# A change to a kernel

A Trainium2 kernel in Tile for eight cores. Each change is traced through the code before it is run; then its result is given, and at the end why.

## The inputs

From the reference program:

~~~python
D_MODEL = 2048
BATCH = 1
SEQ = 256
DEPTH = 1
MIX_WIDTH = D_MODEL
POOL_WIDTH = MIX_WIDTH // 2
POOL_WINDOWS = (2, 4, 8, 16)
POOL_GROUPS = len(POOL_WINDOWS)
POOL_GROUP_DIM = POOL_WIDTH // POOL_GROUPS
NSA_HEADS = 16
NSA_HEAD_DIM = (MIX_WIDTH - POOL_WIDTH) // NSA_HEADS
NSA_KV_GROUPS = 4
NSA_Q_PER_KV = NSA_HEADS // NSA_KV_GROUPS
KV_WIDTH = NSA_KV_GROUPS * NSA_HEAD_DIM
N_BRANCH = 3
CMP_BLOCK = 32
CMP_STRIDE = 16
CMP_HIDDEN = 256
SEL_BLOCK = 64
N_SEL = 8
WINDOW = 512
Q_BLOCK = 128
FORCE_SCORE = 1e4
IN_SPLITS = (POOL_WIDTH, NSA_HEADS * NSA_HEAD_DIM) + (KV_WIDTH,) * 6 + (NSA_HEADS * N_BRANCH,)
IN_WIDTH = sum(IN_SPLITS)
REL_BUCKETS = 32
REL_MAX_DIST = 128
PEER_HEADS = 8
PEER_N_KEYS = 128
PEER_N_EXPERTS = PEER_N_KEYS * PEER_N_KEYS
PEER_QUERY_DIM = 256
PEER_TOPK = 16
PEER_CHUNK = 128
PLE_DIM = 256
RMS_EPS = 1e-6
NEG_INF = -1e30
kernel_name = 'hybrid_pool_nsa_peer_block'
~~~

The reference program's inputs, by name, type and shape, before any split over the cores:

~~~text
x: bfloat16 [1, 256, 2048]
p: bfloat16 [1, 1, 256, 256]
rel_bias: bfloat16 [32, 16]
mix_norm_w: bfloat16 [1, 2048]
w_in: bfloat16 [1, 2048, 3632]
q_norm_w: bfloat16 [1, 64]
k_norm_w: bfloat16 [1, 64]
cmp_k_pos: bfloat16 [1, 32, 64]
cmp_k_w1: bfloat16 [1, 2048, 256]
cmp_k_b1: bfloat16 [1, 256]
cmp_k_w2: bfloat16 [1, 256, 64]
cmp_v_pos: bfloat16 [1, 32, 64]
cmp_v_w1: bfloat16 [1, 2048, 256]
cmp_v_b1: bfloat16 [1, 256]
cmp_v_w2: bfloat16 [1, 256, 64]
pool_w: bfloat16 [1, 4, 256, 256]
pool_scale: bfloat16 [1, 1024]
w_out: bfloat16 [1, 2048, 2048]
ffn_norm_w: bfloat16 [1, 2048]
peer_w_q: bfloat16 [1, 2048, 2048]
peer_sub_keys: bfloat16 [1, 8, 2, 128, 128]
peer_u: bfloat16 [1, 16384, 2048]
peer_v: bfloat16 [1, 16384, 2048]
ple_norm_w: bfloat16 [1, 2048]
ple_w_gate: bfloat16 [1, 2048, 2048]
ple_w_proj: bfloat16 [1, 256, 2048]
~~~

## The kernel

This version passes the check below.

~~~python
import math
import numpy as np
import concourse.bass as bass
import concourse.tile as tile
from concourse import mybir
BF = mybir.dt.bfloat16
F16 = mybir.dt.float16
F32 = mybir.dt.float32
U32 = mybir.dt.uint32
U16 = mybir.dt.uint16
ALU = mybir.AluOpType
ACTF = mybir.ActivationFunctionType
AX = mybir.AxisListType
G8 = [list(range(8))]
C8 = ("core_a", "core_b", "hbm")
EPS = 1e-6
FS = 1.0 / 16
PS = 1.0 / 64
def input_shard_spec():
    return {
        "rel_bias": (None, C8),
        "pool_w": (None, ("core_a", "core_b"), None, "hbm"),
        "pool_scale": (None, C8),
        "w_out": (None, None, C8),
        "cmp_k_pos": (None, "hbm", None),
        "cmp_v_pos": (None, "hbm", None),
        "cmp_k_w1": (None, "hbm", None),
        "cmp_v_w1": (None, "hbm", None),
        "peer_w_q": (None, None, C8),
        "peer_sub_keys": (None, C8, None, None, None),
        "peer_u": (None, C8, None),
        "peer_v": (None, C8, None),
        "ple_w_gate": (None, None, C8),
        "ple_w_proj": (None, None, C8),
    }
def _consts():
    idn = np.eye(128, dtype=np.float32)
    flip = idn[::-1].copy()
    sel = np.zeros((128, 2, 64), np.float32)
    for a in range(2):
        for n in range(64):
            sel[2 * n + a, a, n] = 1.0
    m = np.arange(512)
    rel = 256 - m
    r = np.maximum(rel, 0)
    logr = np.log(np.maximum(r, 1).astype(np.float32) / 16).astype(np.float32)
    large = 16 + (logr / np.float32(math.log(8.0)) * 16).astype(np.int32)
    bk = np.where(r < 16, r, np.minimum(large, 31))
    oh = np.zeros((33, 512), np.float32)
    for j in range(512):
        oh[bk[j] if rel[j] >= 0 else 32, j] = 1.0
    band = np.zeros((4, 256, 256), np.float32)
    for g, w in enumerate((2, 4, 8, 16)):
        for t in range(256):
            lo = max(t + 1 - w, 0)
            band[g, lo : t + 1, t] = 1.0 / (t + 1 - lo)
            band[g, t, t] -= 1.0
    return idn, flip, sel, oh, band
def kernel(tc, ins, outs):
    body(tc, ins, outs)
def body(tc, ins, outs, tap=None):
    nc = tc.nc
    if tap is None:
        tap = lambda name, ap: None
    out = outs[0][0]
    class Seq:
        def __init__(self, eng):
            self._eng = eng
        def __getattr__(self, name):
            f = getattr(self._eng, name)
            def call(*a, **k):
                r = f(*a, **k)
                tc.keep_in_program_order(r)
                return r
            return call
    V, S, T, P, Q = Seq(nc.vector), Seq(nc.scalar), Seq(nc.tensor), Seq(nc.gpsimd), Seq(nc.sync)
    idn, flip, sel, oh, band = _consts()
    import ml_dtypes
    bf = ml_dtypes.bfloat16
    iota = np.broadcast_to(np.arange(128, dtype=np.float32), (128, 128))
    u16 = lambda a, dt: np.ascontiguousarray(a.astype(dt)).view(np.uint16)
    c_all = nc.inline_tensor(
        np.concatenate(
            [
                u16(idn, bf),
                u16(flip, bf),
                u16(idn, np.float16),
                u16(np.ones((128, 128)), np.float16),
                u16(iota, np.float16),
                u16(sel.reshape(128, 128), np.float16),
            ],
            1,
        ),
        name="c_all",
    )
    c_id = nc.inline_tensor(idn.astype(bf), name="c_id")
    c_oh = nc.inline_tensor(oh.astype(bf), name="c_oh")
    c_band = nc.inline_tensor(band.astype(np.float16), name="c_band")
    pid_s = nc.sync.partition_id()
    pid_v = nc.vector.partition_id()
    pid_a = nc.scalar.partition_id()
    grp_s = pid_s // 2
    grp_v = pid_v // 2
    grp_a = pid_a // 2
    half_v = pid_v % 2
    dq = Q
    def after(inst, other):
        tc.add_manual_dep(
            inst.ins,
            other.ins.name,
            mybir.DependencyInfo(mybir.DependencyClass.Sync, mybir.DependencyReason.DATA),
            reason="turns on the DMA engines",
        )
        return inst
    ctx = []
    def enter(cm):
        v = cm.__enter__()
        ctx.append(cm)
        return v
    k0 = enter(tc.sbuf_pool(name="k0", bufs=1))
    rg = enter(tc.sbuf_pool(name="rg", bufs=1))
    ps = enter(tc.psum_pool(name="ps", bufs=1))
    SL = 4096
    def acc(shape, dt=F32, name="acc"):
        return ps.tile(shape, dt, name=name, tag="acc", bufs=2)
    def pst(shape, dt=F32, name="put"):
        return ps.tile(shape, dt, name=name, tag="ut", bufs=2)
    def ptr(shape, dt, name="ptr"):
        return ps.tile(shape, dt, name=name, tag="tr", bufs=2)
    def psm(shape, dt=F32, name="psm"):
        return ps.tile(shape, dt, name=name, tag="sm", bufs=2)
    def kt(shape, dt, name, **kw):
        return k0.tile(shape, dt, name=name, **kw)
    def rt(shape, dt, name, off):
        return rg.tile(shape, dt, name=name, offset=off * SL)
    class Coll:
        def __init__(self, shared, n):
            self.cm = tc.collective(replica_groups=G8, shared_outs=shared, sems=n)
            self.cc = self.cm.__enter__()
            self.k = 0
        def send(self, dst, src, **kw):
            sem = self.cc.sems[self.k]
            self.k += 1
            inc = self.cc.remote_dma_broadcast_einops(dst, src, remote_sem=sem, **kw)
            self.cc.wait_inc(sem, inc, acquire=[dst])
        def gather2(self, dsts, srcs, whole):
            sem = self.cc.sems[self.k]
            self.k += 1
            incs = []
            def part(z):
                incs.append(
                    self.cc.remote_dma_broadcast_einops(
                        dsts[z], srcs[z], remote_sem=sem, repeat="R p f -> S p R f"
                    )
                )
                if len(incs) == len(dsts):
                    self.cc.wait_inc(sem, sum(incs), acquire=[whole])
            return part
        def gather(self, dst, src):
            self.send(dst, src, repeat="R p f -> S p R f")
        def alltoall(self, dst, src):
            self.send(dst, src, rearrange="R p S f -> S p R f")
        def close(self):
            self.cm.__exit__(None, None, None)
    x_nat = rt([128, 2, 2048], BF, "x_nat", 4)
    call = kt([128, 768], U16, "call")
    mixw_n = kt([16, 128], BF, "mixw_n")
    NP = 326
    w_in = rt([128, 16, NP], BF, "w_in", 8)
    w_us = rt([128, 16, 256], BF, "w_us", 2)
    w_in_d = ins["w_in"][0].rearrange("(k p) c -> p k c", p=128)
    rb = kt([33, 2], BF, "rb")
    c_ohs = kt([33, 512], BF, "c_ohs")
    aq = S
    wz = kt([128, 128], BF, "wz")
    identb = kt([128, 128], BF, "identb")
    V.memset(wz[:], 0.0)
    V.memset(rb[32:33, :], -1e30)
    tiny = kt([128, 1], F32, "tiny")
    tiny2 = kt([128, 1], F32, "tiny2")
    V.memset(tiny[:], 0.0)
    dq.dma_start(out=mixw_n[:], in_=ins["mix_norm_w"][0].rearrange("(k p) -> k p", p=128))
    dq.dma_start(out=identb[:], in_=c_id[:, :])
    for i in range(2):
        dq.dma_start(out=x_nat[:, i, :], in_=ins["x"][0, 128 * i : 128 * i + 128, :])
    S.activation(tiny2[:], tiny[:], ACTF.Square)
    for q in range(4):
        dq.dma_start(
            out=w_in[:, 4 * q : 4 * q + 4, :],
            in_=w_in_d[:, 4 * q : 4 * q + 4, bass.ds(pid_s * NP + 1024, NP)],
        )
    def load_us(q):
        return dq.dma_start(
            out=w_us[:, 8 * q : 8 * q + 8, :], in_=w_in_d[:, 8 * q : 8 * q + 8, bass.ds(grp_s * 256, 256)]
        )
    load_us(0)
    P.dma_start(out=rb[0:32, :], in_=ins["rel_bias"][:, :])
    P.dma_start(out=c_ohs[:], in_=c_oh[:, :])
    P.dma_start(out=call[:], in_=c_all[:, :])
    qkw = kt([64, 2], BF, "qkw")
    P.dma_start(out=qkw[:, 0:1], in_=ins["q_norm_w"][0].rearrange("(p o) -> p o", o=1))
    P.dma_start(out=qkw[:, 1:2], in_=ins["k_norm_w"][0].rearrange("(p o) -> p o", o=1))
    identb = identb[:]
    flipb = call[:, 128:256].bitcast(BF)
    ident, ones16, iota16 = (call[:, 128 * z : 128 * z + 128].bitcast(F16) for z in (2, 3, 4))
    selm = call[:, 640:768].bitcast(F16).rearrange("p (a n) -> p a n", a=2)
    pos_n = []
    for z, kv in enumerate(("k", "v")):
        pn = kt([16, 64], BF, "pos" + kv)
        P.dma_start(out=pn[:], in_=ins["cmp_%s_pos" % kv][0])
        pos_n.append(pn)
    b1t = []
    for z, kv in enumerate(("k", "v")):
        bt = kt([128, 2], BF, "b1" + kv)
        P.dma_start(out=bt[:], in_=ins["cmp_%s_b1" % kv][0].rearrange("(m p) -> p m", p=128))
        b1t.append(bt)
    w1 = []
    for z, kv in enumerate(("k", "v")):
        w1.append(rt([128, 8, 256], BF, "w1" + kv, 12 + z))
    def load_w1(z):
        return dq.dma_start(
            out=w1[z][:], in_=ins["cmp_%s_w1" % "kv"[z]][0].rearrange("(m p) c -> p m c", p=128)
        )
    xc = kt([128, 2, 256], BF, "xc")
    fw_b = kt([128, 2], BF, "fw_b")
    pw_b = kt([128, 2], BF, "pw_b")
    sk_nat = kt([128, 2, 128], BF, "sk_nat")
    u_d, v_d = ins["peer_u"][0], ins["peer_v"][0]
    un, uT, vt, vq = {}, {}, {}, {}
    def load_u(j):
        un[j] = kt([128, 2048], BF, "un%d" % j, tag="un", bufs=3)
        return dq.dma_start(out=un[j][:], in_=u_d[j * 128 : (j + 1) * 128, :])
    def load_v(j):
        vt[j] = rt([128, 2048], BF, "vt%d" % j, 16 + j if j < 6 else j - 6)
        vq[j] = dq.dma_start(out=vt[j][:], in_=v_d[j * 128 : (j + 1) * 128, :])
        if j >= 2:
            after(vq[j], vq[j - 2])
    PR = [rt([128, 8, NP], F16, "PR%d" % i, 16 + 2 * i) for i in range(2)]
    poR = kt([128, 8, 256], F16, "poR")
    atR = [kt([128, 8, 128], F16, "atR%d" % i) for i in range(2)]
    x1R = [kt([128, 8, 256], F16, "x1R%d" % i) for i in range(2)]
    ssR = [kt([128, 8, 1], F32, "ssR%d" % i) for i in range(2)]
    rm = [kt([128, 8, 48], F16, "rm%d" % i) for i in range(2)]
    Wr = [kt([128, 8, 256], F16, "Wr%d" % i) for i in range(2)]
    hR = rt([128, 8, 60], F16, "hR", 14)
    c1 = Coll([t[:] for t in PR + [hR, poR] + atR + x1R + ssR + rm + Wr], 16)
    mhalf = kt([128, 16], F32, "mhalf")
    V.memset(mhalf[:], -0.5)
    onesf = kt([128, 1], F32, "onesf")
    V.memset(onesf[:], 1.0)
    def rsqrt_mean(dst, ssq, n, scale, shape, name):
        t = kt(shape, F32, name + "_t")
        c2 = 1.0 / (scale * scale)
        V.tensor_scalar(out=t[:], in0=ssq, scalar1=c2 / n, scalar2=EPS * c2, op0=ALU.mult, op1=ALU.add)
        P.tensor_tensor(out=dst, in0=t[:], in1=mhalf[0 : shape[0], 0 : int(np.prod(shape[1:]))], op=ALU.pow)
    ssq0 = kt([128, 2], F32, "ssq0")
    junk = rt([128, 2048], BF, "junk", 0)
    rstd0 = kt([128, 2], F32, "rstd0")
    xT = rt([128, 16, 256], F16, "xT", 6)
    wp0 = acc([128, 512], F32, "warm")
    def warm(n):
        for z in range(n):
            T.matmul(wp0[:, 0:128], wz[:], wz[:], start=True, stop=True)
    warm(22)
    mwp = psm([128, 16], BF, name="mwp")
    T.transpose(mwp[:], mixw_n[:], identb[0:16, 0:16])
    warm(8)
    mixwf = kt([128, 16], F32, "mixwf")
    V.tensor_copy(mixwf[:], mwp[:])
    pr_own = kt([128, 2, NP], F16, "pr_own")
    pts = [pst([128, 4, 256], BF, "xTp0"), pst([128, 4, 256], BF, "xTp1")]
    pts += [ptr([128, 4, 256], BF, "xTp2"), ptr([128, 4, 256], BF, "xTp3")]
    for i in range(2):
        for k in range(16):
            T.transpose(
                pts[k // 4][:, k % 4, i * 128 : (i + 1) * 128], x_nat[:, i, k * 128 : (k + 1) * 128], identb
            )
        if i == 0:
            warm(10)
        S.activation(junk[:], x_nat[:, i, :], ACTF.Square, accum_out=ssq0[:, i : i + 1])
    for k in range(16):
        if k % 4 != 3:
            V.tensor_scalar_mul(xT[:, k, :], pts[k // 4][:, k % 4, :], mixwf[:, k : k + 1])
        else:
            S.activation(xT[:, k, :], pts[k // 4][:, k % 4, :], ACTF.Copy, scale=mixwf[:, k : k + 1])
    HW = NP // 2
    pps = [[acc([128, HW], name="prp") for i in range(2)], [psm([128, HW], name="prq") for i in range(2)]]
    def in_proj(c, lo, hi):
        for k in range(lo, hi):
            for i in range(2):
                T.matmul(
                    pps[c][i][:],
                    xT[:, k, i * 128 : (i + 1) * 128],
                    w_in[:, k, c * HW : (c + 1) * HW],
                    start=(k == 0),
                    stop=(k == 15),
                )
    for k in range(8):
        in_proj(0, k, k + 1)
        in_proj(1, k, k + 1)
    in_proj(0, 8, 12)
    rsqrt_mean(rstd0[:], ssq0[:], 2048, 1.0, [128, 2], "rstd0")
    in_proj(0, 12, 16)
    rtp = ptr([2, 512], F32, "rtp")
    T.matmul(rtp[:], rb[:], c_ohs[:], start=True, stop=True)
    in_proj(1, 8, 16)
    halves = [slice(c * HW, (c + 1) * HW) for c in range(2)]
    send = [
        c1.gather2([PR[i][:, :, cs] for cs in halves], [pr_own[:, i, cs] for cs in halves], PR[i][:]) for i in range(2)
    ]
    for c in range(2):
        own0 = V.tensor_scalar_mul(pr_own[:, 0, halves[c]], pps[c][0][:], rstd0[:, 0:1])
        own1 = S.activation(pr_own[:, 1, halves[c]], pps[c][1][:], ACTF.Copy, scale=rstd0[:, 1:2])
        for i in range(2):
            send[i](c)
        if c == 0:
            rts = kt([2, 512], BF, "rts")
            S.copy(rts[:], rtp[:])
            BR = kt([128, 2, 384], BF, "BR")
            for h in range(2):
                row = rts[h : h + 1, 1:2]
                aq.dma_start(
                    out=BR[:, h, :], in_=bass.AP(tensor=rts.tensor, offset=row.offset, ap=[row.ap[0], [1, 128], [1, 384]])
                )
    us = kt([128, 2, 256], F16, "us")
    ups = [pst([128, 256], name="ups") for i in range(2)]
    def in_us(lo, hi):
        for k in range(lo, hi):
            for i in range(2):
                T.matmul(
                    ups[i][:], xT[:, k, i * 128 : (i + 1) * 128], w_us[:, k, :], start=(k == 0), stop=(k == 15)
                )
    in_us(0, 8)
    S.activation(tiny2[:], tiny[:], ACTF.Gelu)
    qkwf = kt([64, 2], F32, "qkwf")
    V.tensor_scalar_mul(qkwf[:, 0:1], qkw[:, 0:1], 0.125)
    V.tensor_copy(qkwf[:, 1:2], qkw[:, 1:2])
    posT = []
    for kv in range(2):
        pp = psm([128, 8], name="posp")
        for a in range(2):
            T.matmul(pp[64 * a : 64 * a + 64, :], pos_n[kv][:], selm[0:16, a, 0:8], start=True, stop=True)
        pt = kt([128, 8], F32, "posT%d" % kv)
        V.tensor_copy(pt[:], pp[:])
        posT.append(pt)
    after(after(load_w1(0), own1), own0)
    load_w1(1)
    load_us(1)
    bandt = kt([128, 2, 256], F16, "bandt")
    dq.dma_start(out=bandt[:], in_=c_band[bass.ds(grp_s, 1), :, :].rearrange("o (k p) t -> p (o k) t", p=128))
    w2 = []
    for z, kv in enumerate(("k", "v")):
        w2t = kt([128, 2, 64], BF, "w2" + kv)
        P.dma_start(out=w2t[:], in_=ins["cmp_%s_w2" % kv][0].rearrange("(m p) c -> p m c", p=128))
        w2.append(w2t)
    poolw = kt([128, 2, 128], BF, "poolw")
    P.dma_start(out=poolw[:], in_=ins["pool_w"][0, 0].rearrange("(k p) c -> p k c", p=128))
    pscale_b = kt([128, 1], BF, "pscale_b")
    P.dma_start(out=pscale_b[:], in_=ins["pool_scale"][0].rearrange("(p o) -> p o", o=1))
    w_out_d = ins["w_out"][0].rearrange("(k p) c -> p k c", p=128)
    w_out = rt([128, 16, 256], BF, "w_out", 20)
    def load_rest(first):
        after(dq.dma_start(out=w_out[:, 0:8, :], in_=w_out_d[:, 0:8, :]), first)
        dq.dma_start(out=w_out[:, 8:16, :], in_=w_out_d[:, 8:16, :])
        dq.dma_start(out=xc[:], in_=ins["x"][0, :, bass.ds(pid_s * 256, 256)].rearrange("(i p) c -> p i c", p=128))
        dq.dma_start(out=fw_b[:], in_=ins["ffn_norm_w"][0, bass.ds(pid_s * 256, 256)].rearrange("(k p) -> p k", p=128))
        dq.dma_start(out=pw_b[:], in_=ins["ple_norm_w"][0, bass.ds(pid_s * 256, 256)].rearrange("(k p) -> p k", p=128))
        dq.dma_start(out=sk_nat[:], in_=ins["peer_sub_keys"][0, 0].rearrange("s k d -> k s d"))
    w_q = kt([128, 16, 256], BF, "w_q", tag="wsq", bufs=1)
    units = []
    for j in range(16):
        units += [(j, 0), (j, 1)]
    def fill_pe():
        j, hf = units.pop(0)
        if j not in un:
            load_u(j)
        if hf == 0:
            uT[j] = rt([128, 16, 128], BF, "uT%d" % j, j)
        up = pst([128, 8, 128], BF, "up")
        for k in range(8):
            T.transpose(up[:, k, :], un[j][:, (hf * 8 + k) * 128 : (hf * 8 + k + 1) * 128], identb)
        if hf == 1 and 2 <= j < 13 and j + 3 not in un:
            load_u(j + 3)
        def out(e):
            if e == "v":
                V.tensor_copy(uT[j][:, 8 * hf : 8 * hf + 8, :], up[:])
            else:
                S.copy(uT[j][:, 8 * hf : 8 * hf + 8, :], up[:])
        return out
    def fill(engines):
        for e in engines:
            if units:
                fill_pe()(e)
    qk = kt([128, 2, 4, 64], F16, "qk")
    kvs = kt([128, 2, 6, 64], F16, "kvs")
    gts = kt([128, 2, 6], F32, "gts")
    qkn = kt([128, 2, 4, 64], F16, "qkn")
    qkT = kt([64, 4, 256], F16, "qkT", tag="ti", bufs=1)
    gsg = kt([128, 2, 6], F32, "gsg")
    prf = [PR[i][:].rearrange("p r f -> p (r f)") for i in range(2)]
    def slices(i):
        V.tensor_copy(
            kvs[:, i], prf[i][:, 1024:2560].rearrange("p (j c) -> p j c", j=6)[:, :, bass.ds(grp_v * 64, 64)]
        )
        V.tensor_copy(qk[:, i, 0:2], prf[i][:, bass.ds(pid_v * 128, 128)].rearrange("p (h d) -> p h d", h=2))
        S.activation(gts[:, i], prf[i][:, bass.ds(pid_a * 6 + 2560, 6)], ACTF.Tanh, scale=0.5)
    rr = [kt([128, 4], F32, "rr%d" % i) for i in range(2)]
    def squares(i):
        sq = kt([128, 4, 64], F32, "sq", tag="td", bufs=2)
        V.tensor_copy(qk[:, i, 2:4], kvs[:, i, 2:6:2])
        if i == 0:
            V.tensor_mul(sq[:], qk[:, i], qk[:, i])
        else:
            S.activation(sq[:], qk[:, i], ACTF.Square)
        return sq
    def norms(i, sq):
        ss = kt([128, 4], F32, "ss", bufs=2)
        V.reduce_sum(ss[:], sq[:], axis=AX.X)
        rsqrt_mean(rr[i][:], ss[:], 64, 1.0, [128, 4], "qkr%d" % i)
    def qk_n(i):
        V.tensor_tensor(
            out=qkn[:, i], in0=qk[:, i], in1=rr[i][:].unsqueeze(2).to_broadcast([128, 4, 64]), op=ALU.mult
        )
    def qk_t(i, on_act):
        tp = ptr([64, 4, 128], F16, "qkTp")
        for j in range(4):
            T.transpose(tp[:, j, :], qkn[:, i, j, :], ident)
        if on_act:
            S.activation(qkT[:, 0:2, i * 128 : (i + 1) * 128], tp[:, 0:2, :], ACTF.Copy, scale=qkwf[:, 0:1])
        else:
            V.tensor_scalar_mul(qkT[:, 0:2, i * 128 : (i + 1) * 128], tp[:, 0:2, :], qkwf[:, 0:1])
        if on_act:
            S.activation(qkT[:, 2:4, i * 128 : (i + 1) * 128], tp[:, 2:4, :], ACTF.Copy, scale=qkwf[:, 1:2])
        else:
            V.tensor_scalar_mul(qkT[:, 2:4, i * 128 : (i + 1) * 128], tp[:, 2:4, :], qkwf[:, 1:2])
        V.tensor_scalar(out=gsg[:, i], in0=gts[:, i], scalar1=0.5, scalar2=0.5, op0=ALU.mult, op1=ALU.add)
    kcT = kt([64, 16], F16, "kcT")
    vcm = kt([16, 64], F16, "vcm")
    Fs = []
    def cmp_fold(kv):
        ep = ptr([128, 128], F32, "ep")
        for i in range(2):
            for a in range(2):
                T.matmul(
                    ep[64 * a : 64 * a + 64, 64 * i : 64 * i + 64], kvs[:, i, kv, :], selm[:, a, :], start=True, stop=True
                )
        F = kt([128, 8, 16], F16, "F%d" % kv)
        V.tensor_tensor(
            out=F[:, :, 0:15],
            in0=ep[:, bass.ds(half_v * 8, 120)].rearrange("p (j m) -> p m j", m=8),
            in1=posT[kv][:].unsqueeze(2).to_broadcast([128, 8, 15]),
            op=ALU.add,
        )
        Fs.append(F)
    hp = ptr([128, 2, 2, 16], F32, "hp")
    h_own = kt([128, 60], F16, "h_own")
    h_sum = kt([128, 60], F32, "h_sum")
    hT = kt([128, 2, 2, 15], F16, "hTc")
    def cmp_hidden(kv):
        for hh in range(2):
            for m in range(8):
                T.matmul(
                    hp[:, kv, hh, 0:15],
                    w1[kv][:, m, hh * 128 : (hh + 1) * 128],
                    Fs[kv][:, m, 0:15],
                    start=(m == 0),
                    stop=(m == 7),
                )
    def cmp_send():
        r = V.tensor_tensor(
            out=h_own[:].rearrange("p (z j) -> p z j", z=4),
            in0=hp[:].rearrange("p k h j -> p (k h) j")[:, :, 0:15],
            in1=b1h[:].unsqueeze(2).to_broadcast([128, 4, 15]),
            op=ALU.add,
        )
        c1.gather(hR[:], h_own[:])
        load_rest(r)
        load_u(0)
        load_u(1)
    def cmp_gelu():
        hRf = hR[:].rearrange("p r f -> p (r f)")
        V.tensor_tensor(
            out=h_sum[:], in0=hRf[:, bass.ds(grp_v * 120, 60)], in1=hRf[:, bass.ds(grp_v * 120 + 60, 60)], op=ALU.add
        )
        S.activation(hT[:].rearrange("p k h j -> p (k h j)"), h_sum[:], ACTF.Gelu)
    def cmp_out(kv):
        cp = ptr([15, 64], F32, "cp")
        for hh in range(2):
            T.matmul(cp[:], hT[:, kv, hh, :], w2[kv][:, hh, :], start=(hh == 0), stop=(hh == 1))
        if kv == 1:
            V.tensor_copy(vcm[0:15, :], cp[:])
            return
        sqc = kt([15, 64], F32, "sqc")
        ssc = kt([15, 1], F32, "ssc")
        S.activation(sqc[:], cp[:], ACTF.Square, accum_out=ssc[:])
        rc = kt([15, 1], F32, "rc")
        rsqrt_mean(rc[:], ssc[:], 64, 1.0, [15, 1], "rc")
        return cp, rc
    def cmp_norm(kcs, rc, mid):
        kcn = kt([15, 64], F16, "kcn")
        V.tensor_scalar_mul(kcn[:], kcs[:], rc[:])
        ktp = ptr([64, 16], F16, "ktp")
        T.transpose(ktp[:, 0:15], kcn[:], ident[0:15, 0:15])
        mid()
        V.tensor_scalar_mul(kcT[:, 0:15], ktp[:, 0:15], qkwf[:, 1:2])
    def keep(n, bank):
        wp = bank([128, 4, 128], F32, "wpk")
        for z in range(n):
            T.matmul(wp[:], wz[:], wz[:].unsqueeze(1).to_broadcast([128, 4, 128]), start=True, stop=True)
    poT = kt([128, 256], F16, "poT")
    mxd = kt([128, 2, 256], F16, "mxd", tag="th_", bufs=1)
    def pool_mix(ch):
        mp = pst([128, 256], F32, "mp")
        T.matmul(mp[:], us[:, 0, ch * 128 : (ch + 1) * 128], bandt[:, 0, :], start=True, stop=False)
        T.matmul(mp[:], us[:, 1, ch * 128 : (ch + 1) * 128], bandt[:, 1, :], start=False, stop=True)
        V.tensor_copy(mxd[:, ch, :], mp[:])
    def pool_out():
        yp = pst([128, 256], F32, "yp")
        for ch in range(2):
            T.matmul(yp[:], poolw[:, ch, :], mxd[:, ch, :], start=(ch == 0), stop=(ch == 1))
        po = S.activation(poT[:], yp[:], ACTF.Copy, scale=pscale[:])
        c1.gather(poR[:], poT[:])
        after(dq.dma_start(out=w_q[:], in_=ins["peer_w_q"][0].rearrange("(k p) c -> p k c", p=128)), po)
    atT = kt([128, 2, 128], F16, "atT")
    mx = kt([128, 2, 2, 3], F32, "mx")
    nmx = kt([128, 2, 2, 3], F32, "nmx")
    sme = kt([128, 2, 2, 3], F32, "sme")
    fc = kt([128, 2, 2, 3], F32, "fc")
    pe = [kt([128, 2, 2, 128 * (i + 1)], F16, "pe%d" % i) for i in range(2)]
    pc = kt([128, 4, 16], F16, "pc")
    lps = {}
    def biases():
        lp0 = psm([128, 2, 2, 128], F32, "lp0")
        lp1 = [acc([128, 2, 256], F32, "lp1") for h in range(2)]
        lps.update({(0, 0): lp0[:, 0], (0, 1): lp0[:, 1], (1, 0): lp1[0][:], (1, 1): lp1[1][:], 0: lp0})
        b = BR[:].tensor
        p = BR[:].ap[0]
        o = BR[:].offset
        T.matmul(
            lp0[:], flipb, bass.AP(tensor=b, offset=o + 128, ap=[p, [384, 2], [0, 2], [1, 128]]), start=True, stop=False
        )
        for h in range(2):
            T.matmul(
                lp1[h][:], flipb, bass.AP(tensor=b, offset=o + 384 * h, ap=[p, [0, 2], [1, 256]]), start=True, stop=False
            )
        lc = lps["c"] = psm([128, 2, 2, 16], F32, "lc")
        T.matmul(
            lc[:, :, :, 0:15],
            flipb,
            bass.AP(tensor=b, offset=o + 159, ap=[p, [-128, 2], [384, 2], [16, 15]]),
            start=True,
            stop=False,
        )
    def lmm(i):
        nk = 128 * (i + 1)
        for h in range(2):
            for br in range(2):
                T.matmul(
                    lps[i, h][:, br, :],
                    qkT[:, h, i * 128 : (i + 1) * 128],
                    qkT[:, 2 + br, 0:nk],
                    start=False,
                    stop=br == 1 and (i == 1 or h == 1),
                )
    def lmax(i, heads=(0, 1)):
        if i == 0:
            V.reduce_max(mx[:, 0, :, 1:3], lps[0][:], axis=AX.X)
            nm(i, slice(0, 2))
        else:
            for h in heads:
                V.reduce_max(mx[:, 1, h, 1:3], lps[1, h], axis=AX.X)
                nm(i, slice(h, h + 1))
    def nm(i, h):
        V.tensor_scalar(
            out=nmx[:, i, h, 1:3], in0=mx[:, i, h, 1:3], scalar1=-1e29, scalar2=-1.0, op0=ALU.max, op1=ALU.mult
        )
    def exps(i, heads=(0, 1)):
        for h in heads:
            for br in range(2):
                S.activation(
                    pe[i][:, h, br, :],
                    lps[i, h][:, br, :],
                    ACTF.Exp,
                    bias=nmx[:, i, h, 1 + br : 2 + br],
                    accum_out=sme[:, i, h, 1 + br : 2 + br],
                )
    def cmp_scores():
        lc = lps["c"]
        for i in range(2):
            for h in range(2):
                T.matmul(
                    lc[:, i, h, 0:15],
                    qkT[:, h, i * 128 : (i + 1) * 128],
                    kcT[:, 0:15],
                    start=False,
                    stop=i == 1 and h == 1,
                )
        mxv = mx[:].rearrange("p i h b -> p (i h) b")
        V.reduce_max(mxv[:, :, 0:1], lc[:, :, :, 0:15].rearrange("p i h c -> p (i h) c"), axis=AX.X)
        nmxv = nmx[:].rearrange("p i h b -> p (i h) b")
        V.tensor_scalar(
            out=nmxv[:, :, 0:1], in0=mxv[:, :, 0:1], scalar1=-1e29, scalar2=-1.0, op0=ALU.max, op1=ALU.mult
        )
    def cmp_exps(i):
        lc = lps["c"]
        for h in range(2):
            S.activation(
                pc[:, 2 * i + h, 0:15],
                lc[:, i, h, 0:15],
                ACTF.Exp,
                bias=nmx[:, i, h, 0:1],
                accum_out=sme[:, i, h, 0:1],
            )
    def factors(i, lo, hi):
        f = fc[:, i, :, lo:hi]
        V.tensor_scalar_max(f, sme[:, i, :, lo:hi], 1e-30)
        V.reciprocal(f, f)
        V.tensor_mul(f, f, gsg[:, i].rearrange("p (h b) -> p h b", h=2)[:, :, lo:hi])
    ats = []
    at_p, at_T = {}, {}
    def at_weights(i):
        factors(i, 0, 3)
        for h in range(2):
            V.tensor_scalar_mul(pc[:, 2 * i + h, 0:15], pc[:, 2 * i + h, 0:15], fc[:, i, h, 0:1])
        for h in range(2):
            for br in range(2):
                V.tensor_scalar_mul(pe[i][:, h, br, :], pe[i][:, h, br, :], fc[:, i, h, 1 + br : 2 + br])
    def at_turn(i):
        nt = i + 1
        pts = [ptr([128, 2 * nt + (2 if h == 0 else 0), 128], F16, "pt%d" % h) for h in range(2)]
        ct = pts[0][:, 2 * nt :, :]
        for h in range(2):
            T.transpose(ct[0:15, h, :], pc[:, 2 * i + h, 0:15], ident)
        for h in range(2):
            for br in range(2):
                for kk in range(nt):
                    T.transpose(pts[h][:, br * nt + kk, :], pe[i][:, h, br, kk * 128 : (kk + 1) * 128], ident)
        at_p[i] = pts
    def at_copy(i, engines):
        nt = i + 1
        pts = at_p[i]
        pcT = kt([16, 2, 128], F16, "pcT", bufs=2)
        pT = [kt([128, 4, 128], F16, "pT", tag="tg", bufs=2) for h in range(2)]
        jobs = [(pcT[0:15], pts[0][0:15, 2 * nt :, :]), (pT[0][:, 0 : 2 * nt, :], pts[0][:, 0 : 2 * nt, :])]
        jobs.append((pT[1][:, 0 : 2 * nt, :], pts[1][:]))
        for e, (o, a) in zip(engines, jobs):
            (V.tensor_copy if e == "v" else S.copy)(o, a)
        at_T[i] = pcT, pT
    def at_out(i):
        nt = i + 1
        pcT, pT = at_T[i]
        ot = acc([128, 128], F32, "ot")
        for h in range(2):
            o_ = ot[64 * h : 64 * h + 64, :]
            T.matmul(o_, vcm[0:15, :], pcT[0:15, h, :], start=True, stop=False)
            for br in range(2):
                for kk in range(nt):
                    T.matmul(
                        o_,
                        kvs[:, kk, 3 + 2 * br, :],
                        pT[h][:, br * nt + kk, :],
                        start=False,
                        stop=br == 1 and kk == nt - 1,
                    )
        ats.append(S.copy(atT[:, i, :], ot[:]))
        c1.gather(atR[i][:], atT[:, i, :])
    fw = kt([128, 2], F32, "fw")
    xcT = kt([128, 2, 256], F32, "xcT", tag="ta", bufs=1)
    xcw = kt([128, 2, 256], F32, "xcw", tag="tb", bufs=1)
    skT = kt([128, 2, 128], BF, "skT")
    def prep_xc():
        V.tensor_scalar_mul(fw[:], fw_b[:], FS)
        xcp = psm([128, 2, 256], BF, "xcp")
        for ct in range(2):
            for i in range(2):
                T.transpose(xcp[:, ct, i * 128 : (i + 1) * 128], xc[:, i, ct * 128 : (ct + 1) * 128], identb)
        skp = psm([128, 2, 128], BF, "skp")
        for s in range(2):
            T.transpose(skp[:, s, :], sk_nat[:, s, :], identb)
        return xcp, skp
    def prep_xcw(xcp):
        for ct in range(2):
            S.activation(xcw[:, ct, :], xcp[:, ct, :], ACTF.Copy, scale=fw[:, ct : ct + 1])
    def prep_xcT(xcp, skp):
        S.copy(xcT[:], xcp[:])
        S.copy(skT[:], skp[:])
    xps = {}
    def x1_pool(i, bank):
        xps[i] = [bank([128, 128], F32, "x1p%d" % ct) for ct in range(2)]
        for ct in range(2):
            for r in range(8):
                T.matmul(
                    xps[i][ct][:],
                    w_out[:, r, ct * 128 : (ct + 1) * 128],
                    poR[:, r, i * 128 : (i + 1) * 128],
                    start=(r == 0),
                    stop=False,
                )
    keep(2, acc)
    slices(0)
    sq0 = squares(0)
    slices(1)
    norms(0, sq0)
    sq1 = squares(1)
    b1h = kt([128, 4], F32, "b1h")
    cmp_fold(0)
    cmp_fold(1)
    keep(1, acc)
    norms(1, sq1)
    qk_n(0)
    biases()
    keep(4, ptr)
    qk_t(0, True)
    for kv in range(2):
        S.mul(b1h[:, 2 * kv : 2 * kv + 2], b1t[kv][:], 0.5)
    qk_n(1)
    cmp_hidden(0)
    cmp_hidden(1)
    cmp_send()
    lmm(0)
    qk_t(1, False)
    in_us(8, 9)
    lmax(0)
    lmm(1)
    in_us(9, 12)
    cmp_gelu()
    lmax(1, (0,))
    kcs_rc = cmp_out(0)
    in_us(12, 16)
    keep(2, ptr)
    S.activation(tiny2[:], tiny[:], ACTF.Exp)
    lmax(1, (1,))
    exps(0)
    cmp_norm(*kcs_rc, lambda: keep(1, ptr))
    cmp_scores()
    V.tensor_scalar_mul(us[:, 0], ups[0][:], rstd0[:, 0:1])
    V.tensor_scalar_mul(us[:, 1], ups[1][:], rstd0[:, 1:2])
    cmp_exps(0)
    cmp_out(1)
    keep(3, ptr)
    exps(1)
    cmp_exps(1)
    at_weights(0)
    pool_mix(0)
    pool_mix(1)
    keep(1, ptr)
    at_turn(0)
    at_copy(0, "aaa")
    pscale = kt([128, 1], F32, "pscalef")
    S.copy(pscale[:], pscale_b[:])
    pool_out()
    at_weights(1)
    xs = prep_xc()
    at_out(0)
    after(load_u(2), ats[0])
    prep_xcw(xs[0])
    keep(1, acc)
    at_turn(1)
    x1_pool(0, pst)
    at_copy(1, "vva")
    at_out(1)
    prep_xcT(*xs)
    x1T = kt([128, 2, 256], F32, "x1T")
    m1 = kt([128, 2, 256], F16, "m1")
    m1i = []
    m1s = kt([128, 2], F32, "m1s")
    def x1_stage(i):
        xp = xps[i]
        tsl = slice(i * 128, (i + 1) * 128)
        for ct in range(2):
            for r in range(8):
                T.matmul(
                    xp[ct][:],
                    w_out[:, 8 + r, ct * 128 : (ct + 1) * 128],
                    atR[i][:, r, :],
                    start=False,
                    stop=(r == 7),
                )
            m = V.scalar_tensor_tensor(
                out=m1[:, i, ct * 128 : (ct + 1) * 128],
                in0=xp[ct][:],
                scalar=fw[:, ct : ct + 1],
                in1=xcw[:, ct, tsl],
                op0=ALU.mult,
                op1=ALU.add,
            )
        m1i.append(m)
        c1.gather(x1R[i][:], m1[:, i, :])
        sqx = kt([128, 2, 128], F32, "sqx", tag="td", bufs=2)
        for ct in range(2):
            V.tensor_add(x1T[:, ct, tsl], xp[ct][:], xcT[:, ct, tsl])
            S.activation(sqx[:, ct], x1T[:, ct, tsl], ACTF.Square)
        def ssq():
            sp = ptr([128, 1], F32, "ssp")
            for ct in range(2):
                T.matmul(sp[:], sqx[:, ct, :], onesf[:], start=(ct == 0), stop=(ct == 1))
            V.tensor_copy(m1s[:, i : i + 1], sp[:])
            c1.gather(ssR[i][:], m1s[:, i : i + 1])
        return ssq
    qpT = kt([128, 2, 2, 128], F16, "qpT")
    r1 = kt([128, 2], F32, "r1")
    R1 = kt([128, 2, 128], F32, "R1")
    ssb = kt([128, 2, 2, 128], F32, "ssb", tag="tcc", bufs=1)
    top = kt([128, 2, 2, 16], F32, "top")
    tix = kt([128, 2, 2, 16], U32, "tix")
    best = kt([128, 2, 16], F32, "best")
    bpos = kt([128, 2, 16], U32, "bpos")
    tixf = kt([128, 2, 2, 16], F32, "tixf")
    p12 = kt([128, 2, 2, 16], U32, "p12")
    p12f = kt([128, 2, 2, 16], F32, "p12f")
    m2 = kt([128, 2, 3, 16], F16, "m2")
    nb = kt([128, 2], F32, "nb")
    eb = kt([128, 2, 16], F32, "eb")
    se = kt([128, 2], F32, "se")
    def rstd1(i):
        st = kt([128, 1], F32, "st1", bufs=2)
        V.reduce_sum(st[:], ssR[i][:].rearrange("p r o -> p (r o)"), axis=AX.X)
        rsqrt_mean(r1[:, i : i + 1], st[:], 2048, 1.0 / FS, [128, 1], "r1_%d" % i)
        dg = kt([128, 128], F16, "dg", bufs=2)
        V.tensor_scalar_mul(dg[:], ident, r1[:, i : i + 1])
        def spread():
            rp = psm([128, 128], name="rp")
            T.matmul(rp[:], ones16, dg[:], start=True, stop=True)
            S.copy(R1[:, i, :], rp[:])
        return spread
    def x1k(i, k):
        return x1R[i][:, k // 2, (k % 2) * 128 : (k % 2) * 128 + 128]
    def query(i, mid=lambda: None):
        qp = ptr([128, 2, 128], F32, "qp")
        for s in range(2):
            for k in range(16):
                T.matmul(
                    qp[:, s, :], w_q[:, k, s * 128 : (s + 1) * 128], x1k(i, k), start=(k == 0), stop=(k == 15)
                )
        S.copy(qpT[:, i], qp[:])
        mid()
        sp = psm([128, 2, 128], name="scp")
        for s in range(2):
            T.matmul(sp[:, s, :], qpT[:, i, s, :], skT[:, s, :], start=True, stop=True)
        S.copy(ssb[:, i], sp[:])
    def topk(i):
        sc = [ssb[:, i, s, :] for s in range(2)]
        s2 = [kt([128, 128], F32, "s2", bufs=2) for s in range(2)]
        for s in range(2):
            V.max(out=top[:, i, s, 0:8], in_=sc[s])
        for s in range(2):
            V.max_index(out=tix[:, i, s, 0:8], in_max=top[:, i, s, 0:8], in_values=sc[s])
            V.match_replace(out=s2[s][:], in_to_replace=top[:, i, s, 0:8], in_values=sc[s], imm_value=-3e38)
        yield
        for s in range(2):
            V.max(out=top[:, i, s, 8:16], in_=s2[s][:])
        for s in range(2):
            V.max_index(out=tix[:, i, s, 8:16], in_max=top[:, i, s, 8:16], in_values=s2[s][:])
        yield
        V.tensor_copy(tixf[:, i], tix[:, i])
        cd = kt([128, 16, 16], F32, "cd", tag="tj", bufs=1)
        V.tensor_tensor(
            out=cd[:],
            in0=top[:, i, 0, :].unsqueeze(2).to_broadcast([128, 16, 16]),
            in1=top[:, i, 1, :].unsqueeze(1).to_broadcast([128, 16, 16]),
            op=ALU.add,
        )
        cdf = cd[:].rearrange("p a b -> p (a b)")
        V.max(out=best[:, i, 0:8], in_=cdf)
        V.max_index(out=bpos[:, i, 0:8], in_max=best[:, i, 0:8], in_values=cdf)
        cd2 = kt([128, 256], F32, "cd2", tag="tk", bufs=1)
        V.match_replace(out=cd2[:], in_to_replace=best[:, i, 0:8], in_values=cdf, imm_value=-3e38)
        V.max(out=best[:, i, 8:16], in_=cd2[:])
        V.max_index(out=bpos[:, i, 8:16], in_max=best[:, i, 8:16], in_values=cd2[:])
        V.tensor_single_scalar(out=p12[:, i, 0], in_=bpos[:, i], scalar=4, op=ALU.logical_shift_right)
        V.tensor_single_scalar(out=p12[:, i, 1], in_=bpos[:, i], scalar=15, op=ALU.bitwise_and)
        V.tensor_copy(p12f[:, i], p12[:, i])
        V.tensor_scalar(
            out=nb[:, i : i + 1], in0=best[:, i, 0:1], scalar1=r1[:, i : i + 1], scalar2=-1.0, op0=ALU.mult, op1=ALU.mult
        )
        yield
        eq = [kt([128, 16, 16], F32, "eq", tag="te", bufs=2) for s in range(2)]
        for s in range(2):
            V.tensor_tensor(
                out=eq[s][:],
                in0=p12f[:, i, s].unsqueeze(2).to_broadcast([128, 16, 16]),
                in1=iota16[:, 0:16].unsqueeze(1).to_broadcast([128, 16, 16]),
                op=ALU.is_equal,
            )
        for s in range(2):
            V.tensor_tensor(
                out=eq[s][:], in0=eq[s][:], in1=tixf[:, i, s].unsqueeze(1).to_broadcast([128, 16, 16]), op=ALU.mult
            )
        for s in range(2):
            with nc.allow_low_precision(reason="integers below 128"):
                V.reduce_sum(m2[:, i, 1 + s, :], eq[s][:], axis=AX.X)
        S.activation(
            eb[:, i], best[:, i], ACTF.Exp, bias=nb[:, i : i + 1], scale=r1[:, i : i + 1], accum_out=se[:, i : i + 1]
        )
        yield
        V.reciprocal(se[:, i : i + 1], se[:, i : i + 1])
        V.tensor_scalar_mul(m2[:, i, 0, :], eb[:, i], se[:, i : i + 1])
        c1.gather(rm[i][:], m2[:, i].rearrange("p f k -> p (f k)"))
    hG = kt([128, 16, 256], F16, "hG")
    def routing(i):
        rc_ = kt([128, 3, 8, 16], F16, "rc_")
        V.tensor_copy(rc_[:], rm[i][:].rearrange("p r (f k) -> p f r k", f=3))
        enp = ptr([128, 3, 128], F16, "enp")
        for f in range(3):
            T.transpose(enp[:, f, :], rc_[:, f].rearrange("p r k -> p (r k)"), ident)
        EN = kt([128, 3, 16], F32, "EN", bufs=2)
        V.tensor_copy(EN[:], enp[:, :, bass.ds(pid_v * 16, 16)])
        Ws = kt([128, 8, 16, 16], F16, "Ws%d" % i, tag="sd", bufs=2)
        for q in range(4):
            Aq = kt([128, 4, 128], F16, "Aq", bufs=2)
            Bq = kt([128, 4, 128], F16, "Bq", tag="tg", bufs=2)
            for z in range(4):
                t = 4 * q + z
                V.tensor_scalar(
                    out=Aq[:, z], in0=iota16, scalar1=EN[:, 1, t : t + 1], scalar2=EN[:, 0, t : t + 1],
                    op0=ALU.is_equal, op1=ALU.mult,
                )
                (V if z == 3 else P).tensor_scalar(
                    out=Bq[:, z], in0=iota16, scalar1=EN[:, 2, t : t + 1], scalar2=None, op0=ALU.is_equal
                )
            yield
            wp = psm([128, 4, 128], name="wp")
            for z in range(4):
                T.matmul(wp[:, z, :], Bq[:, z, :], Aq[:, z, :], start=True, stop=True)
            S.copy(Ws[:].rearrange("p s j t -> p t (s j)")[:, 4 * q : 4 * q + 4, :], wp[:])
        c1.alltoall(Wr[i][:], Ws[:].rearrange("p s j t -> p s (j t)"))
    def weigh(i):
        wv = Wr[i][:].rearrange("p r (j t) -> p j r t", j=16)
        for q in range(4):
            hv = hG[:, 4 * q : 4 * q + 4, i * 128 : (i + 1) * 128].rearrange("p j (r t) -> p j r t", r=8)
            V.tensor_tensor(out=hv, in0=hv, in1=wv[:, 4 * q : 4 * q + 4], op=ALU.mult)
    hps = {}
    def fp(i, j, fills=("", "")):
        g, z = j // 4, j % 4
        while units and units[0][0] <= j:
            fill("a")
        if z == 0:
            hps[i, g] = acc([128, 4, 128], name="hp2")
        for k in range(16):
            T.matmul(hps[i, g][:, z, :], uT[j][:, k, :], x1k(i, k), start=(k == 0), stop=(k == 15))
            if k % 8 == 7:
                fill(fills[k // 8])
    def ev(i, g):
        hv = hG[:, 4 * g : 4 * g + 4, i * 128 : (i + 1) * 128]
        V.tensor_tensor(
            out=hv, in0=hps[i, g][:], in1=R1[:, i, :].unsqueeze(1).to_broadcast([128, 4, 128]), op=ALU.mult
        )
    def gel(i, g):
        hv = hG[:, 4 * g : 4 * g + 4, i * 128 : (i + 1) * 128]
        S.activation(hv, hv, ACTF.Gelu)
    def step(g, n=1):
        for _ in range(n):
            next(g, None)
    ssq0_ = x1_stage(0)
    after(load_u(3), m1i[0])
    x1_pool(1, psm)
    e2 = fill_pe()
    ssq0_()
    e2("a")
    e3 = fill_pe()
    ssq1_ = x1_stage(1)
    after(load_u(4), m1i[1])
    e3("a")
    e4 = fill_pe()
    query(0)
    e4("v")
    ssq1_()
    tk0, tk1 = topk(0), topk(1)
    fp(0, 0, "aa")
    rp0 = rstd1(0)
    step(tk0, 2)
    fp(0, 1, "aa")
    rp0()
    query(1, lambda: fp(0, 2, "aa"))
    step(tk0)
    step(tk0)
    rp1 = rstd1(1)
    fp(0, 3, "aa")
    rp1()
    ev(0, 0)
    step(tk0)
    fp(0, 4, "aa")
    step(tk1, 2)
    fp(0, 5, "aa")
    step(tk1)
    fp(0, 6, "aa")
    step(tk1)
    fp(0, 7, "aa")
    ev(0, 1)
    step(tk1)
    rt0 = routing(0)
    fp(0, 8, "aa")
    gel(0, 0)
    step(rt0)
    for j in range(9, 12):
        fp(0, j, "va")
        step(rt0)
    ev(0, 2)
    gel(0, 1)
    step(rt0)
    fp(0, 12, "va")
    gel(0, 2)
    rt1 = routing(1)
    fp(0, 13, "va")
    step(rt1)
    fp(0, 14)
    fp(0, 15)
    ev(0, 3)
    gel(0, 3)
    for j in range(6):
        load_v(j)
    for g in range(4):
        for j in range(4 * g, 4 * g + 4):
            fp(1, j)
            if j % 3 == 2:
                step(rt1)
            if j >= 8:
                load_v(j - 2)
        ev(1, g)
        gel(1, g)
        if g == 1:
            weigh(0)
        if g == 2:
            w_g = kt([128, 16, 256], BF, "w_g", tag="wsq", bufs=1)
            dq.dma_start(out=w_g[:], in_=ins["ple_w_gate"][0].rearrange("(k p) c -> p k c", p=128))
            p_nat = kt([128, 2, 256], BF, "p_nat")
            dq.dma_start(out=p_nat[:], in_=ins["p"][0, 0].rearrange("(i p) f -> p i f", p=128))
            w_proj = kt([128, 2, 256], BF, "w_proj")
            dq.dma_start(out=w_proj[:], in_=ins["ple_w_proj"][0].rearrange("(k p) c -> p k c", p=128))
    load_v(14)
    load_v(15)
    rs0 = kt([128, 8, 256], F16, "rs0", tag="sd", bufs=2)
    vps = [acc([128, 512], name="vp0"), acc([128, 512], name="vp1"), pst([128, 512], name="vp2"), pst([128, 512], name="vp3")]
    def sp0(lo, hi):
        for j in range(lo, hi):
            for d in range(4):
                T.matmul(
                    vps[d][:], hG[:, j, 0:128], vt[j][:, d * 512 : (d + 1) * 512], start=(j == 0), stop=(j == 15)
                )
    sp0(0, 8)
    weigh(1)
    pw = kt([128, 2], F32, "pw")
    V.tensor_scalar_mul(pw[:], pw_b[:], PS)
    identf = kt([128, 128], F32, "identf")
    V.tensor_copy(identf[:], ident)
    sp0(8, 10)
    ppp = ptr([128, 2, 256], BF, "ppp")
    for fk in range(2):
        for i in range(2):
            T.transpose(ppp[:, fk, i * 128 : (i + 1) * 128], p_nat[:, i, fk * 128 : (fk + 1) * 128], identb)
    pTs = kt([128, 2, 256], BF, "pTs")
    S.copy(pTs[:], ppp[:])
    sp0(10, 11)
    pph = kt([128, 2, 256], F32, "pph", tag="ti", bufs=1)
    for i in range(2):
        pp2 = psm([128, 256], name="pp2")
        for fk in range(2):
            T.matmul(pp2[:], pTs[:, fk, i * 128 : (i + 1) * 128], w_proj[:, fk, :], start=(fk == 0), stop=(fk == 1))
        S.mul(pph[:, i, :], pp2[:], 0.5)
    sp0(11, 12)
    x1n = kt([128, 2, 256], F32, "x1n", tag="tcc", bufs=1)
    for i in range(2):
        np_ = psm([128, 256], name="x1np")
        for ct in range(2):
            T.transpose(np_[:, ct * 128 : (ct + 1) * 128], x1T[:, ct, i * 128 : (i + 1) * 128], identf[:])
        S.copy(x1n[:, i, :], np_[:])
    c1.close()
    rr0 = rt([128, 8, 256], F16, "rr0", 10)
    rr1 = rt([128, 4, 8, 64], F16, "rr1", 11)
    x2R = [rt([128, 2, 8, 128], F16, "x2R%d" % i, 12 + i) for i in range(2)]
    fR = [rt([128, 8, 256], BF, "fR%d" % i, 14 + i) for i in range(2)]
    s2R = [kt([128, 8, 1 + i], F32, "s2R%d" % i) for i in range(2)]
    c2 = Coll([t[:] for t in [rr0, rr1] + x2R + fR + s2R], 15)
    x2n = kt([128, 2, 256], F32, "x2n", tag="ta", bufs=1)
    m3 = kt([128, 2, 2, 128], F16, "m3", tag="th_", bufs=1)
    m3s = kt([128, 3], F32, "m3s")
    x1pw = kt([128, 128], F32, "x1pw", tag="tb", bufs=1)
    S.activation(x1pw[64:128], x1T[64:128, 1, 128:256], ACTF.Copy, scale=pw[64:128, 1:2])
    def x2_turn(i, c0, n):
        ct, z = c0 // 128, c0 % 128
        pp = ptr([128, 128], F32, "ppT")
        T.transpose(pp[z : z + n, :], x2n[:, i, c0 : c0 + n], identf[:])
        S.activation(m3[z : z + n, i, ct, :], pp[z : z + n, :], ACTF.Copy, scale=pw[z : z + n, ct : ct + 1])
        c2.gather(x2R[i][z : z + n, ct], m3[z : z + n, i, ct, :])
    def ssq_part(i, lo, hi, col):
        sq2 = kt([128, 256], F32, "sq2", tag="tk", bufs=1)
        S.activation(sq2[:, lo:hi], x2n[:, i, lo:hi], ACTF.Square, accum_out=m3s[:, col : col + 1])
    gps = {}
    def gate(i, ct):
        if ct == 0:
            gps[i] = psm([128, 256], name="gp")
        for r in range(8):
            T.matmul(
                gps[i][:], x2R[i][:, ct, r, :], w_g[:, 2 * r + ct, :], start=(ct == 0 and r == 0), stop=(ct == 1 and r == 7)
            )
    def finish(i):
        st = kt([128, 1], F32, "st2", bufs=2)
        V.reduce_sum(st[:], s2R[i][:].rearrange("p r o -> p (r o)"), axis=AX.X)
        r2 = kt([128, 1], F32, "r2", bufs=2)
        rsqrt_mean(r2[:], st[:], 2048, 0.5 / PS, [128, 1], "r2_%d" % i)
        th = kt([128, 256], F32, "th", tag="te", bufs=2)
        S.activation(th[:], gps[i][:], ACTF.Tanh, scale=r2[:])
        V.scalar_tensor_tensor(out=th[:], in0=th[:], scalar=1.0, in1=pph[:, i, :], op0=ALU.add, op1=ALU.mult)
        fin = kt([128, 256], BF, "fin", bufs=2)
        V.tensor_add(fin[:], th[:], x2n[:, i, :])
        for z in range(0, 128, 128 // (1 + i)):
            zz = slice(z, z + 128 // (1 + i))
            c2.gather(fR[i][zz], fin[zz])
        for z in range(0, 128, 128 // (1 + i)):
            zz = slice(z, z + 128 // (1 + i))
            (S if z else Q).dma_start(
                out=out[i * 128 + zz.start : i * 128 + zz.stop, :], in_=fR[i][zz].rearrange("p r c -> p (r c)")
            )
    sp0(12, 16)
    for d in range(4):
        o_ = rs0[:, 2 * d : 2 * d + 2, :].rearrange("p s c -> p (s c)")
        if d % 2 == 0:
            V.tensor_copy(o_, vps[d][:])
        else:
            S.copy(o_, vps[d][:])
    c2.alltoall(rr0[:], rs0[:])
    def sum0():
        V.reduce_sum(x2n[:, 0, :], rr0[:].rearrange("p r c -> p c r"), axis=AX.X)
        V.tensor_add(x2n[:, 0, :], x2n[:, 0, :], x1n[:, 0, :])
    rs1 = kt([128, 4, 8, 64], F16, "rs1", tag="sd", bufs=2)
    def sp1(q, mid=lambda: None):
        for hf in range(2):
            vp = acc([128, 4, 64], name="vq")
            for j in range(16):
                T.matmul(
                    vp[:],
                    hG[:, j, 128:256],
                    vt[j][:].rearrange("p (s c) -> p s c", s=8)[:, 4 * hf : 4 * hf + 4, 64 * q : 64 * q + 64],
                    start=(j == 0),
                    stop=(j == 15),
                )
            if hf == 0:
                S.copy(rs1[:, q, 0:4], vp[:])
                mid()
            elif q < 3:
                S.copy(rs1[:, q, 4:8], vp[:])
            else:
                V.tensor_copy(rs1[:, q, 4:8], vp[:])
        c2.alltoall(rr1[:, q], rs1[:, q])
    def sum1(q):
        c = slice(64 * q, 64 * q + 64)
        V.reduce_sum(x2n[:, 1, c], rr1[:, q].rearrange("p r c -> p c r"), axis=AX.X)
        V.tensor_add(x2n[:, 1, c], x2n[:, 1, c], x1n[:, 1, c])
    def sum1_last():
        sum1(3)
        pp = ptr([128, 128], F32, "ppT1")
        for r in range(8):
            T.matmul(pp[64:128, :], rr1[:, 3, r, :], ident, start=(r == 0), stop=(r == 7))
        V.scalar_tensor_tensor(
            out=m3[64:128, 1, 1, :], in0=pp[64:128, :], scalar=pw[64:128, 1:2], in1=x1pw[64:128], op0=ALU.mult, op1=ALU.add
        )
        c2.gather(x2R[1][64:128, 1], m3[64:128, 1, 1, :])
        ssq_part(1, 192, 256, 2)
        c2.gather(s2R[1][:], m3s[:, 1:3])
    def turn0():
        x2_turn(0, 0, 128)
        x2_turn(0, 128, 128)
    def keep_warm(n):
        wp = pst([128, 512], name="wp1")
        for z in range(n):
            T.matmul(wp[:], wz[:], vt[z % 8][:, 0:512], start=True, stop=True)
    def mid2():
        sum1(1)
        gate(0, 0)
        gate(0, 1)
        x2_turn(1, 0, 128)
        finish(0)
    sum0()
    sp1(0)
    ssq_part(0, 0, 256, 0)
    c2.gather(s2R[0][:], m3s[:, 0:1])
    sp1(1, turn0)
    sum1(0)
    sp1(2, mid2)
    sp1(3)
    sum1(2)
    gate(1, 0)
    x2_turn(1, 128, 64)
    ssq_part(1, 0, 192, 1)
    sum1_last()
    keep_warm(4)
    gate(1, 1)
    finish(1)
    tap("x2n", x2n[:])
    c2.close()
    for cm in reversed(ctx):
        cm.__exit__(None, None, None)
~~~

## The check

Each version is built for the chip and then run in the instruction-level simulator with its race detector on. The run must end, and the outputs must be finite and agree with the reference within bounds. A version can fail by a data race, a semaphore race, a deadlock, NaN or inf, wrong values, a read of memory that it has not written, or a refusal by the build. The simulator fills memory that was never written with NaN and refuses most reads of bytes that still belong to an earlier tile. Tile gives a tile its slot at its first write; tiles of one tag take their slots in the order in which the code first writes them, while other ready work may be reordered; a deadlock over slots is found when the kernel is built.

## Change 1, to the kernel above

~~~diff
--- before.py
+++ after.py
@@ -370,13 +370,13 @@
     units = []
     for j in range(16):
         units += [(j, 0), (j, 1)]
-    def fill_pe():
+    def fill_pe(bank=pst):
         j, hf = units.pop(0)
         if j not in un:
             load_u(j)
         if hf == 0:
             uT[j] = rt([128, 16, 128], BF, "uT%d" % j, j)
-        up = pst([128, 8, 128], BF, "up")
+        up = bank([128, 8, 128], BF, "up")
         for k in range(8):
             T.transpose(up[:, k, :], un[j][:, (hf * 8 + k) * 128 : (hf * 8 + k + 1) * 128], identb)
         if hf == 1 and 2 <= j < 13 and j + 3 not in un:
@@ -752,13 +752,17 @@
     at_weights(1)
     xs = prep_xc()
     at_out(0)
-    after(load_u(2), ats[0])
     prep_xcw(xs[0])
-    keep(1, acc)
+    e0 = fill_pe(acc)
     at_turn(1)
+    at_copy(1, "vva")
+    e0("v")
+    e0 = fill_pe(acc)
+    e1 = fill_pe(ptr)
+    e0("v")
+    at_out(1)
     x1_pool(0, pst)
-    at_copy(1, "vva")
-    at_out(1)
+    e1("v")
     prep_xcT(*xs)
     x1T = kt([128, 2, 256], F32, "x1T")
     m1 = kt([128, 2, 256], F16, "m1")
@@ -834,7 +838,7 @@
                 )
         S.copy(qpT[:, i], qp[:])
         mid()
-        sp = psm([128, 2, 128], name="scp")
+        sp = ptr([128, 2, 128], F32, "scp")
         for s in range(2):
             T.matmul(sp[:, s, :], qpT[:, i, s, :], skT[:, s, :], start=True, stop=True)
         S.copy(ssb[:, i], sp[:])
@@ -952,18 +956,15 @@
         for _ in range(n):
             next(g, None)
     ssq0_ = x1_stage(0)
-    after(load_u(3), m1i[0])
+    after(load_u(2), m1i[0])
     x1_pool(1, psm)
     e2 = fill_pe()
     ssq0_()
-    e2("a")
-    e3 = fill_pe()
+    e2("v")
     ssq1_ = x1_stage(1)
-    after(load_u(4), m1i[1])
-    e3("a")
-    e4 = fill_pe()
-    query(0)
-    e4("v")
+    after(load_u(3), m1i[1])
+    load_u(4)
+    query(0, lambda: fill("v"))
     ssq1_()
     tk0, tk1 = topk(0), topk(1)
     fp(0, 0, "aa")
~~~

### Trace

1. Hunks, in order.
   - `fill_pe(bank=pst)`: the `up` tile (8 x 128 x 2 B = 2048 B, one bank) can take another PSUM tag.
   - Attention tail: `after(load_u(2), ats[0])` and `keep(1, acc)` go. Units (0,0) and (0,1) go to `acc`, unit (1,0) to `ptr`. `x1_pool(0, pst)` moves behind `at_out(1)`.
   - `query`: `scp` moves from tag `sm` to tag `tr`, 2 x 128 x 4 = 1024 B.
   - x1 part: `load_u(2)` after `m1i[0]`, `load_u(3)` after `m1i[1]`, `load_u(4)` free. `e2` drains on V, `e3`/`e4` go, and `query(0, lambda: fill("v"))` adds one unit.

2. PSUM capacity. Four tags of two slots each, no tile above 2048 B: eight banks, as before. `scp` in F32 and `up` in BF fit, and the bf16 transpose output still has the input dtype. The pairs are dense 128-element runs, so the Trainium skill's rule that a 2-byte PE transpose writes whole 4-byte words is met. Nothing grows.

3. Tag `acc` by first write: `lp1`, `lp1`, `ot`(0), `up`(0,0), `up`(0,1), `ot`(1), then `hp2`. Could T wait on a slot freed only by something behind it?
   - `ot`(0) and `up`(0,0) take the `lp1` banks, last read by `exps(1)` on S, which is earlier in program order.
   - `up`(0,1) needs `ot`(0) gone: `S.copy(atT[:, 0, :], ot[:])` precedes it on S, and its matmuls precede it on T.
   - `ot`(1) needs `up`(0,0) gone: the first `e0("v")` stands on V behind two copies of `at_copy(1, "vva")`, whose inputs come from `at_turn(1)`, already ahead on T.
   - `hp2` waits for `up`(0,1) and `ot`(1), both drained well before `fp(0, 0)`.
   Every release precedes its waiter, so this tag closes no cycle.

4. The name `e0` is assigned twice. Does the second assignment lose the first drain? The first `e0("v")` is called before the second `e0 = fill_pe(acc)`. Each `out` closes over its own call's `j`, `hf`, `up`. Halves 0 and 1 of `uT[0]` are both written.

5. Tag `tr`: `pt0`, `pt1` of `at_turn(1)`, `up`(1,0), `ssp`(0), `qp`(0), `scp`(0), `ssp`(1), `qp`(1), `scp`(1), then `enp`.
   - `up`(1,0) needs `pt0`, read by the two V jobs of `at_copy(1)`; both precede it.
   - `ssp`(0) needs `pt1`, copied by S in the same call.
   - `qp`(0) needs `up`(1,0), drained by `e1("v")` before `x1_stage(0)`.
   - `scp`(0) needs `ssp`(0), copied to `m1s` inside `ssq0_()`, called earlier.
   - `ssp`(1) needs `qp`(0), read by `S.copy(qpT[:, i], qp[:])`; `qp`(1) needs `scp`(0), read by `S.copy(ssb[:, i], sp[:])`.
   - `scp`(1) needs `ssp`(1), copied in `ssq1_()`.
   Two slots suffice throughout. `scp`'s two single-matmul groups each start and stop at once, so clearing the bank's bits costs nothing.

6. Tag `ut`: `yp`, `x1p0`, `x1p1`, `up`(1,1), `up`(2,0). The x1 tiles of part 0 are held from `x1_pool(0)` to the V adds of `x1_stage(0)`. The units that would have needed this tag in between use `acc` and `ptr`. `e2 = fill_pe()` follows `x1_stage(0)` on T, and its slot comes from V instructions that wait only on earlier T matmuls. `up`(2,0) inside `query(0)` takes the other x1 bank. For `sm`, `x1_pool(1, psm)` takes `xcp` and `skp`, both read by S in `prep_xcT`, as in program order; `scp` no longer competes. No wait points backwards.

7. Open accumulation: `x1_pool` leaves its groups open (`stop=False`) until `x1_stage`. Does a start by another tile clear their bits? The Trainium skill says a `first_mm` write clears the bits of its own 2 KiB bank only. The open tiles own their `ut` or `sm` banks until their final reads, and intermediate units use different slots. Partial sums survive.

8. `un`, three slots. `load_u(0)` and `load_u(1)` are still called in `cmp_send`, so units (0,0), (0,1), (1,0), (1,1) read loaded tiles; the `j not in un` branch is not taken. `load_u(2)` takes the fresh third slot. `load_u(3)` needs un0, last read by unit (0,1) before `at_out(1)`. `load_u(4)` needs un1, last read by `e2`'s transposes, ahead of `x1_stage(1)` on T. Unit (2,0) in `query(0)` reads un2, already requested. Unit (2,1) in `fp(0, 0, "aa")` then calls `load_u(5)`, which takes un2's slot after those transposes. Later, j = 12 requests un15, so the rotation holds. `dq` order is 2, 3, 4, 5; none waits on anything that waits for a later load.

9. The manual dependencies: `m1i` gets one entry per `x1_stage`, after the `ct` loop. `m1i[0]` exists when `load_u(2)` is written and `m1i[1]` when `load_u(3)` is. The V instructions behind them need `atR`, `poR` and `xcw`, none loaded behind these DMAs.

10. `rg` overlaps, now written earlier: `uT0` at offset 0 covers `junk`, last written by the Square activations at the start. `uT1` at 1 covers no printed earlier tile. `uT2` at offset 2 covers `w_us` (8192 B, offsets 2 and 3), last read by `in_us(12, 16)`. All precede, and Tile orders the reuse through the overlapping tiles' accessors.

11. Unit count: 32 in all. Five are now used before `fp(0, 0)`, three earlier. `fp` 0 to 8 use 18 (23), 9 to 11 use six (29), 12 uses two (31), 13 uses the last; its second fill finds `units` empty, which `if units` guards. For a middle trip, `fp(0, 2)` inside `query(1)` begins with nine used, that is through (4,0), so `uT[2]` is whole. `fp(0, 15)` finds `uT[15]` whole.

12. Collectives: the send order stays poR, atR0, atR1, x1R0, ssR0, x1R1, ssR1, so each semaphore index keeps its tile and the total stays 16. `x1_pool(0)` still follows `c1.gather(poR[:], poT[:])` and its acquire. The removed `keep(1, acc)` wrote only a scratch tile that nobody read.

13. Weighing. No fault was met: slots, loads, indices and sends all close. The riskiest new access is `ot`(1) in an `acc` bank lent to `up`(0,0), closed by the first `e0("v")` ahead of `at_out(1)`. The version is forecast to pass, with slight doubt left for scheduler behaviour.

Verdict before the run: it passes the check (chance of passing: 90 in 100).

### Result

The version passed the check.

## Why change 1 passed

A near version deadlocked:

~~~text
concourse.bass_interp.DeadlockException: Deadlock detected!
Tile un5_966 (needed by I-967, InstDMACopy from kernel.py::72) is waiting for a slot of tag 'un' of pool 'k0' (bufs=3); all of that tag's slots are held by un2_713, un3_845, un4_881.
Tile scp_928 (needed by I-929, InstMatmult from kernel.py::72) is waiting for a slot of tag 'sm' of pool 'ps' (bufs=2); all of that tag's slots are held by x1p0_847, x1p1_848.
If the tiles on a line above must be live at the same time, raise bufs= for their tag or give some of them another tag.
Core 0, ins I-930, InstMatmult from kernel.py::72 deadlocked waiting for instruction I-929, InstMatmult from kernel.py::72 to start in instruction I-930
[cut]
~~~

From that version to this one:

~~~diff
--- before.py
+++ after.py
@@ -753,5 +753,4 @@
     xs = prep_xc()
     at_out(0)
-    after(load_u(2), ats[0])
     prep_xcw(xs[0])
     e0 = fill_pe(acc)
@@ -840,5 +839,5 @@
         S.copy(qpT[:, i], qp[:])
         mid()
-        sp = psm([128, 2, 128], name="scp")
+        sp = ptr([128, 2, 128], F32, "scp")
         for s in range(2):
             T.matmul(sp[:, s, :], qpT[:, i, s, :], skT[:, s, :], start=True, stop=True)
@@ -958,13 +957,13 @@
             next(g, None)
     ssq0_ = x1_stage(0)
-    after(load_u(3), m1i[0])
+    after(load_u(2), m1i[0])
     x1_pool(1, psm)
     e2 = fill_pe()
     ssq0_()
     e2("v")
+    ssq1_ = x1_stage(1)
+    after(load_u(3), m1i[1])
     load_u(4)
     query(0, lambda: fill("v"))
-    ssq1_ = x1_stage(1)
-    fill("a")
     ssq1_()
     tk0, tk1 = topk(0), topk(1)
~~~

The tightest place is PSUM around `query(0)`. `x1_pool(1, psm)` fills both slots of tag `sm` with x1 tiles and leaves them open (`stop=False`). They come free only when V has read them in `x1_stage(1)`, whose matmuls must run on T first.

The near version put `query(0, lambda: fill("v"))` ahead of `ssq1_ = x1_stage(1)`, with `sp = psm([128, 2, 128], name="scp")`. Its message names the pair: scp_928, needed by I-929, waits for `sm`, held by x1p0_847 and x1p1_848. T keeps program order, so the releasing matmuls stood behind I-929; I-930 was already queued behind it. The un5_966 line is likely a consequence: un2_713 is released by unit (2,1), the later `fill("a")`, also behind I-929 on T.

Of this version's differences, two bear on the cycle, and by the code each opens it: `x1_stage(1)` now precedes `query(0)`, and `scp` takes tag `tr`. One alone was not run. In `tr` the slot for `scp` comes from `ssp`(0), copied in `ssq0_()`. The original kernel also kept `scp` in `sm`, protected by `x1_stage(1)` standing before `query(0)`.

The rule comes from the code and message: on an engine held to program order, when all of a tag's slots are held, the release of the slot that a tile waits for must not depend on work behind that tile's first write.

On a chip. No chip run of this version is shown, and a pass in the simulator leaves that open.

The trace in hindsight. Steps 5 and 6 decided it: the slots of `tr` are followed through `scp`, and step 6 notes that on `sm` "scp no longer competes". Neither states that `x1_stage(1)` ahead of `query(0)` would free `sm` by itself. One statement is false. Step 6 says the `ut` slot "comes from V instructions that wait only on earlier T matmuls"; those instructions also read `xcw` and `xcT`, which S writes in `prep_xcw` and `prep_xcT`, both earlier in the code, so the close stands. Two others are loose. Step 6 speaks of units "in between" on `acc` and `ptr`, but the code writes units (0,0), (0,1) and (1,0) ahead of `x1_pool(0, pst)`, and only the drain `e1("v")` falls between it and `x1_stage(0)`. The total of 16 in step 12 holds for the semaphores that `c1` reserves; its sends take 14 of them. The result settles the closing doubt about scheduler behaviour for this build. No step rested on left-out lines.

To carry over. When a change moves a tile's first write or the stage that drains a tag's open accumulators, check for every tag that the instructions freeing its slots stand ahead of the next first write on the engine held to program order.
